# A change to a kernel

A Trainium2 kernel in raw Bass. Each change is traced through the code before it is run; then its result is given, and at the end why.

## The inputs

From the reference program:

~~~python
D_MODEL = 1024
BATCH = 1
SEQ = 512
DEPTH = 4
N_MIXERS = 3
EPS = 1e-6
N_GLA = (DEPTH + 2) // 3
N_SGU = (DEPTH + 1) // 3
N_FOX = DEPTH // 3
GLA_HEADS = 4
GLA_DK = D_MODEL // (2 * GLA_HEADS)
GLA_DV = D_MODEL // GLA_HEADS
GLA_KD = GLA_HEADS * GLA_DK
GLA_VD = GLA_HEADS * GLA_DV
GLA_RANK = 16
GLA_NORMALIZER = 16.0
GLA_CHUNK = 64
GLA_IN = 2 * GLA_KD + 2 * GLA_VD + GLA_RANK
SGU_WIDTH = D_MODEL
SGU_GROUPS = 4
SGU_GDIM = SGU_WIDTH // SGU_GROUPS
SGU_CHUNK = 128
SGU_IN = 3 * SGU_WIDTH
FOX_HEADS = 16
FOX_DH = 64
FOX_AD = FOX_HEADS * FOX_DH
FOX_BLOCK = 128
FOX_IN = 4 * FOX_AD + FOX_HEADS
FORGET_BIAS_INIT = 2.0
DEPTH_2 = 2
N_MIXERS_2 = 2
NEG_INF = -1e30
MIX_WIDTH = D_MODEL
TOK_WIDTH = 3 * MIX_WIDTH // 4
MEM_WIDTH = MIX_WIDTH // 4
DILATED_GROUPS = ((128, 1), (512, 4), (2048, 16))
ATT_HEAD_DIM = 64
ATT_HEADS = TOK_WIDTH // ATT_HEAD_DIM
HEADS_PER_GROUP = ATT_HEADS // len(DILATED_GROUPS)
BAND_BLOCK = 64
REL_BUCKETS = 32
REL_MAX_DIST = 1024
def setup_inputs(seed=0):
    out = dict(first_inputs(seed))
    for name, value in second_inputs(seed + 1).items():
        if name != "x":
            out[name + "_2"] = value
    return out
def setup_inputs(seed=0):
    import zlib
    import numpy as np
    out = dict(_drawn_inputs(seed))
    spreads = {}
    factors = {'fox_b_f': 75.176, 'dn_out_norm_2': 19.72, 'fox_g_q': 3.718, 'fox_g_k': 3.915}
    for name, (base, spread) in spreads.items():
        noise = np.random.default_rng([zlib.crc32(name.encode()), seed]).standard_normal(out[name].shape)
        drawn = base * np.exp(spread * noise) if base else spread * noise
        out[name] = jnp.asarray(drawn.astype(out[name].dtype))
    for name, factor in factors.items():
        out[name] = (out[name] * factor).astype(out[name].dtype)
    return out
~~~

## The kernel

This version passes the check below. Parts that the changes do not touch are left out, as marked.

~~~python
import itertools
from contextlib import ExitStack
import concourse.bass as bass
from concourse import mybir
F32 = mybir.dt.float32
F32R = mybir.dt.float32r
I8 = mybir.dt.int8
BF16 = mybir.dt.bfloat16
ALU = mybir.AluOpType
ACT = mybir.ActivationFunctionType
AX = mybir.AxisListType.X
P = 128
S = 512
TT = S // P
# ... lines 15 to 22 left out
GH, GDK, GDV = 4, 128, 256
# ... lines 24 to 26 left out
FH, FD = 16, 64
AH, AHG = 12, 4
DILS = (1, 4, 16)
HALF = 64
NBUCKET, MAXDIST = 32, 1024
MH, MD, ML = 4, 64, 256
NH = 6
# ... lines 34 to 41 left out
def program(nc, io, out):
    ctx = ExitStack()
    with ctx:
# ... lines 45 to 50 left out
        PS = ctx.enter_context(nc.psum_tensor("PS", [P, 8, 512], F32))
# ... lines 52 to 63 left out
        ident = sb("ident", [P, P])
        ones = sb("ones", [P, P])
        vrows = sb("vrows", [P, P])
        vcols = sb("vcols", [P, P])
        eps = sb("eps", [P, 1])
# ... lines 69 to 87 left out
        def then_dve(ins):
            own["dve"] += 1
            ins.then_inc(dve_own, 1)
            nc.vector.wait_ge(dve_own, own["dve"])
# ... lines 92 to 347 left out
        start = region("start", xn=([P, TT, D],), mod=([P, 4, 4 * BW],), pad=([P, 2, BW],), tabs=([NBUCKET + 1, 3, 512],),
                       rows=([AHG, 3, 512],), table=([NBUCKET + 1, AH],))
# ... lines 350 to 456 left out
        def pre_act_cols(q, scale, nt, place):
            for k in range(KT):
# ... lines 459 to 462 left out
                nc.scalar.activation(hf[:, k % 2, 0:nt * P], place(k), ACT.Identity, scale=scale[:, k:k + 1],
                                     bias=0.0).then_inc(q.pre.hf, 1)
# ... lines 465 to 589 left out
        def trans_act(cur, nxt, L):
            a = nc.scalar
            n0 = TT * L
            def squares(t):
# ... lines 594 to 600 left out
                a.activation(stat[:, 28 + t:29 + t], stat[:, 16 + t:17 + t], ACT.Sqrt, bias=eps[:]).then_inc(trans.sd, 1)
            def xsquares(t):
# ... lines 603 to 609 left out
                a.activation(stat[:, 8 + t:9 + t], stat[:, t:t + 1], ACT.Sqrt, bias=eps[:]).then_inc(trans.sdx, 1)
            def spread(t):
# ... lines 612 to 616 left out
                for k in range(KT):
                    ins = a.activation(tmp[:, k * P:(k + 1) * P], PS[:, 2 * t + k // 4, (k % 4) * P:(k % 4 + 1) * P],
                                       ACT.Identity, scale=nxt.scale[:, k:k + 1],
                                       bias=nxt.bias[:, k:k + 1] if nxt.bias is not None else 0.0)
# ... lines 621 to 655 left out
        def trans_dve(cur, nxt, L):
            v = nc.vector
            n0 = TT * L
            def post(t):
# ... lines 660 to 670 left out
                v.tensor_tensor(x[:, t, :], x[:, t, :], y, ALU.add).then_inc(x_done, 1)
# ... lines 672 to 712 left out
        def gla_layer(i, j):
# ... lines 714 to 762 left out
            def pe():
                pe_ = nc.tensor
                def part(b, forms, c):
# ... lines 766 to 864 left out
            def act():
# ... lines 866 to 871 left out
                a.activation(r.qT[:], PS[:, 4:8, :], ACT.Copy, scale=float(GDK) ** -0.5).then_inc(ps_evac, 1)
# ... lines 873 to 880 left out
                a.activation(z_, z_, ACT.Ln, bias=1.0).then_inc(q.lab, 1)
# ... lines 882 to 894 left out
                def squares(g):
                    a.wait_ge(q.o, g + 1)
                    for t in range(TT):
                        then_act(a.activation(ajunk[:, 0:GDV], PS[:, 5 + t // 2, (t % 2) * GDV:(t % 2 + 1) * GDV], ACT.Square,
                                              scale=float(GDV) ** -0.5, accum_out=stat[:, 40 + t:41 + t]))
                    a.activation(stat[:, 44:48], stat[:, 40:44], ACT.Sqrt, bias=eps[:]).then_inc(q.rstd, 1)
                for h, g in heads:
                    for l in range(NE):
                        c = NE * g + l
                        a.wait_ge(q.e, c + 1)
                        a.activation(r.E[:, c % 2, :], r.E[:, c % 2, :], ACT.Exp, scale=1 / 16).then_inc(q.ex, 1)
# ... lines 906 to 918 left out
                        if l == 2:
# ... lines 920 to 923 left out
                            a.activation(r.dec[:], b_(h).rearrange("p (t s) -> p t s", t=TT)[:, :, P - 1], ACT.Exp,
                                         scale=1 / 16).then_inc(q.dec, 1)
                            a.activation(r.QX[:], b_(h), ACT.Exp, scale=1 / 16).then_inc(q.dec, 1)
# ... lines 927 to 935 left out
            def pool():
                p = nc.gpsimd
                pool_mod(i + 1, 28)
                for h, g in heads:
                    p.wait_ge(q.b_done, g + 1)
                    bt = b_(h).rearrange("p (t s) -> p t s", t=TT)
                    for l in range(NE):
# ... lines 943 to 951 left out
                        if l == 0:
                            p.tensor_tensor(e.rearrange("p (t s) -> p t s", t=TT),
                                            bt[:, :, P - 1:P].to_broadcast([P, TT, P]), bt, ALU.subtract).then_inc(q.e, 1)
# ... lines 955 to 966 left out
            def dve():
# ... lines 968 to 1009 left out
                for h, g in heads:
                    def copy_level(l):
                        c = NE * g + l
                        v.wait_ge(*((q.pe_e, c + 1) if l else (q.dg, g + 1)))
                        mask = ident[:].bitcast(mybir.dt.int32) if l == 0 else lvl[:, l - 1, :]
# ... lines 1015 to 1070 left out
        def sgu_layer(i, j):
# ... lines 1072 to 1100 left out
            def pe():
# ... lines 1102 to 1107 left out
                def part(b, c0, c1):
# ... lines 1109 to 1129 left out
                t_.matmul(PS[:, 5, :], ones[:], r.wsT[:].rearrange("p g t -> p (g t)"), start=True, stop=True).then_inc(q.wsT, 1)
                part(Z0, 2, 4)
                t_.wait_ge(q.vn, TT)
# ... lines 1133 to 1136 left out
                t_.wait_ge(q.gated, 4)
# ... lines 1138 to 1140 left out
                t_.wait_ge(q.gated, KT)
            def act():
                a = nc.scalar
                for n, b in enumerate(wb):
# ... lines 1145 to 1156 left out
                    if b is V1:
                        a.wait_ge(q.st_done, 1)
                        a.activation(r.rs[:], r.mv[:, :, 1], ACT.Sqrt).then_inc(q.lsd, 1)
            def pool():
                def mask():
# ... lines 1162 to 1165 left out
            def dve():
                v = nc.vector
                def mixed(k):
# ... lines 1169 to 1173 left out
                    v.tensor_tensor(r.usT[:, k, :], r.usT[:, k, :], h, ALU.mult).then_inc(q.gated, 1)
# ... lines 1175 to 1185 left out
                v.tensor_scalar(r.mv[:, :, 1], r.mv[:, :, 1], EPS, None, ALU.add).then_inc(q.st_done, 1)
# ... lines 1187 to 1191 left out
                for t in range(TT):
                    vt = r.v[:, t, :]
                    v.tensor_scalar(vt, vt, r.mv[:, t, 0:1], r.mv[:, t, 1:2], ALU.subtract, ALU.mult).then_inc(q.vn, 1)
# ... lines 1195 to 1210 left out
                v.wait_ge(q.gated, 4)
# ... lines 1212 to 1221 left out
                v.wait_ge(q.gated, KT)
# ... lines 1223 to 1236 left out
        def norm_heads(base, n_tiles, per, bank, banks, sums, sq, tile, gain, rows_at, spread):
            nr = per * n_tiles
            W = P // per
            rr, rhi, rlo = (z[0:nr] for z in rows_at)
            def pe():
                t_ = nc.tensor
                for n in range(n_tiles):
                    t_.wait_ge(lens.sq, base.sq + n + 1)
                    t_.matmul(PS[0:nr, bank, :], sums[:, nr - per * n:2 * nr - per * n], sq(n), start=n == 0,
                              stop=n == n_tiles - 1).then_inc(lens.sum, 1)
                t_.wait_ge(lens.rows, base.rows + 1)
# ... lines 1248 to 1252 left out
            def act(src):
                for n in range(n_tiles):
                    if n >= 2:
                        nc.scalar.wait_ge(lens.sum, base.sum + n - 1)
                    nc.scalar.activation(sq(n), src(n), ACT.Square, scale=float(W) ** -0.5 if per == 2 else 1.0).then_inc(lens.sq, 1)
                nc.scalar.wait_ge(lens.sum, base.sum + n_tiles)
                nc.scalar.activation(rr, PS[0:nr, bank, :], ACT.Sqrt, bias=eps[0:nr]).then_inc(lens.root, 1)
            def dve():
                v = nc.vector
                v.wait_ge(lens.root, base.root + 1)
                then_dve(v.reciprocal(rr, rr))
                then_dve(v.tensor_copy(rhi, rr))
                v.tensor_tensor(rlo, rr, rhi.bitcast(F32), ALU.subtract).then_inc(lens.rows, 1)
# ... lines 1266 to 1270 left out
        def fox_layer(i, j):
# ... lines 1272 to 1278 left out
            r = region(f"fox{j}", qT=([P, KT, S],), kT=([P, KT, S],), v=([P, TT, D],), szT=([P, KT, S],),
                       FR=([P, 4, S],), cm=([P, P],),
                       mask=([P, P], BF16), unit=([P, P], BF16), sums=([P, 4 * FH],), gains=([P, 8],),
# ... lines 1282 to 1304 left out
            def load():
# ... lines 1306 to 1321 left out
                for h in range(FH):
                    if h >= 4:
                        sp.wait_ge(q.ttr, 2 * TT * (h // 2 - 1))
                    sp.dma_start(r.FR[:, h % 4, :], bass.AP(decay_rows.tensor, h * S, [[0, P], [1, S]])).then_inc(FR_in[h % 4], 16)
                for n in range(ob.first + NS, ob.last + 1):
                    sp_chunk(n)
            def pe():
# ... lines 1329 to 1339 left out
                def scores(u):
                    for u2 in (u, u + 1):
                        h, t = units[u2]
                        rows = slice(FD * (h % 2), FD * (h % 2) + FD)
# ... lines 1344 to 1349 left out
                    for u2 in (u, u + 1):
                        t_.matmul(PS[:, u2 % 3, t * P:n], r.unit[:], r.mask[:], start=False, stop=True).then_inc(q.sc, 1)
# ... lines 1352 to 1359 left out
                def values(u):
# ... lines 1361 to 1365 left out
                    for k in range(t + 1):
                        for u2 in (u, u + 1):
                            h = units[u2][0]
                            rows = slice(FD * (h % 2), FD * (h % 2) + FD)
# ... lines 1370 to 1383 left out
            def act():
# ... lines 1385 to 1402 left out
                a.activation(z, z, ACT.Ln, bias=1.0).then_inc(q.lz, 1)
# ... lines 1404 to 1410 left out
                for u, (h, t) in enumerate(units):
                    a.wait_ge(q.ttr, u + 1)
                    p = pb(u)[:, 0:(t + 1) * P]
                    a.activation(p, p, ACT.Exp, scale=-1.0, bias=r.st[:, u % 3, 0:1], accum_out=r.st[:, u % 3, 1:2]).then_inc(q.ex, 1)
# ... lines 1415 to 1429 left out
            def dve():
# ... lines 1431 to 1445 left out
                v.tensor_tensor_scan(r.F, r.FR[0:FH, 1, :], r.F, 0.0, ALU.mult, ALU.add).then_inc(q.F_done, 1)
# ... lines 1447 to 1449 left out
                v.tensor_copy(r.mask[:], r.cm[:]).then_inc(q.cmb, 1)
                nh.dve()
                def scale(u):
# ... lines 1453 to 1464 left out
                for u, (h, t) in enumerate(units):
# ... lines 1466 to 1471 left out
                    v.tensor_tensor_reduce(out=pb(u)[:, 0:n], in0=PS[:, u % 3, 0:n], in1=r.FR[:, h % 4, 0:n], scale=-1.0,
                                           scalar=-NEG, op0=ALU.add, op1=ALU.min, accum_out=r.st[:, u % 3, 0:1]).then_inc(q.ttr, 1)
# ... lines 1474 to 1495 left out
        def softmax_units(units, u0, s0, p0, buf):
# ... lines 1497 to 1538 left out
            def act(out_view, between=None):
# ... lines 1540 to 1549 left out
                for u, w in enumerate(units):
                    a.wait_ge(su.ttr, w.u + 1)
                    p = Pb[:, w.u % 3, 0:w.n]
                    a.activation(p, p, ACT.Exp, scale=-1.0, bias=w.nm, accum_out=w.den).then_inc(su.ex, 1)
# ... lines 1554 to 1563 left out
            def dve(between=None):
                v = nc.vector
                def scale(w):
# ... lines 1567 to 1572 left out
                for u, w in enumerate(units):
# ... lines 1574 to 1576 left out
                    v.tensor_tensor_reduce(out=Pb[:, w.u % 3, 0:w.n], in0=PS[:, w.u % 3, 0:w.n], in1=w.bias, scale=-1.0,
                                           scalar=-NEG, op0=ALU.add, op1=ALU.min, accum_out=w.nm).then_inc(su.ttr, 1)
# ... lines 1579 to 1584 left out
        def memory_units(r):
            units = []
            for pair in range(MH // 2):
                for t, e in itertools.product(range(TT), range(2)):
                    h = 2 * pair + e
                    rows = slice(MD * e, MD * e + MD)
# ... lines 1591 to 1598 left out
        def att_layer(l):
# ... lines 1600 to 1636 left out
            for pair in range(AH // 2):
                for t, e in itertools.product(range(TT), range(2)):
                    h = 2 * pair + e
                    g, hh = h // AHG, h % AHG
                    rows = slice(64 * e, 64 * e + 64)
                    if g == 0:
                        lo, hi = max(t - 1, 0), min(t + 2, TT)
                        k = r.qk[rows, 6 + h // 2, lo * P:hi * P]
                        bias = r.B0[:, hh, (lo - t + 1) * P:(hi - t + 1) * P]
                        tiles = range(lo, hi)
                    else:
                        k = ORDER[g](r.qk[rows, 6 + h // 2, :], t)
                        bias = (r.B1, r.B2)[g - 1][:, hh, :]
# ... lines 1650 to 1682 left out
            def pe():
                t_ = nc.tensor
                def part(b, forms, c0, c1):
# ... lines 1686 to 1729 left out
                def natural_order():
                    for t in range(TT):
                        mm = t_.matmul(PS[:, 7, 64 * t:64 * t + 64], hf[:, 1, t * P:(t + 1) * P], r.nd[:, :, AHG:AH, :], start=True, stop=True)
                    mm.then_inc(q.rt, 1)
# ... lines 1734 to 1761 left out
            def act():
                a = nc.scalar
                a.wait_ge(band_out, 16 * AH)
                for h in range(AH):
                    g, hh = h // AHG, h % AHG
                    dst = (r.B0, r.B1, r.B2)[g][:, hh, :]
                    off = 127 if g == 0 else 255
                    n = 3 * P if g == 0 else P
                    a.dma_start(dst, bass.AP(scr[h].tensor, off, [[511, P], [1, n]])).then_inc(q.toe, 16)
# ... lines 1771 to 1775 left out
                a.activation(dst, src, ACT.Copy, scale=0.125).then_inc(ps_evac, 1)
# ... lines 1777 to 1801 left out
                def between(u):
# ... lines 1803 to 1806 left out
                    if u == NU + 2:
                        a.wait_ge(q.e1, 1)
                        a.activation(r.Ex, r.Ex, ACT.Exp, scale=-1.0).then_inc(q.e2, 1)
# ... lines 1810 to 1817 left out
            def dve():
# ... lines 1819 to 1828 left out
                def lowest():
                    v.wait_ge(q.rt, 1)
# ... lines 1831 to 1933 left out
        def dn_layer(l):
            q = sig("dn", "conv gdve gact gcol mask gr prep eg D Dx nt at "
                    "vte qg ti head root ve rm free")
            q.nrm = lens.nrm
            UN = FH * TT + AH * TT + 2 * MH * TT
            B = Group(xm=UN, pc=UN, xe=UN, te=UN, tm=UN, ym=UN, ve=0, sd=FH * TT + 2 * MH * TT,
                                rm=0, vm=0, sm=AH // 2, rr=AH // 2, os=KT * (DEPTH + 1), kte=0)
            q.xm, q.pc, q.xe, q.te, q.tm, q.ym = su.sc, su.ttr, su.ex, su.pts, su.pt, su.pv
# ... lines 1942 to 1946 left out
            HP = NH
            NL = len(LEVELS)
            r, f_, m_, d_ = overlays(
                "dn", dict(qkvT=([P, 3 * HP, S],), szT=([P, HP, S],), oT=([P, 2, S],), low=([P, TT, 24],),
                           par=([P, 2, 12],), z=([P, TT, 12],), g=([P, TT, 12],), beta=([P, TT, 12],), nbeta=([P, TT, 12],),
                           G=([P, 2, TT, NH],), nE=([P, 2, TT, NH],), L=([P, TT, 12],), eL=([P, TT, 12],),
                           kd=([P, TT, 12],), eps=([P, 1],), tri=([P, 2, P],), cm=([P, 2, P],), zr=([P, P], F32R), sums=([P, 4 * NH],)),
                dict(xn=([P, 2, D],), raw=([P, 2, D],)),
# ... lines 1955 to 1961 stand in the diff
            q.xn = region("dnx", xn=([P, TT, D],)).xn
            mem_raw, mem_n = f_.raw[:], f_.xn[:]
            tile = lambda n: r.qkvT[:, HP * (n % 2) + n // 2, :]
            nh = norm_heads(Group(sq=L0, sum=2 * L0, root=1, rows=1, nrm=L0), 2 * NH, 1, 2, (0, 1), r.sums,
                            lambda n: d_.AT[:, 0, n % 2, :], tile, lambda n: 1.0 if n % 2 else float(P) ** -0.5,
                            (d_.TT[:, 0, 0, :], hT_hi[:, 5, :], hT_lo[:, 5, :]),
                            lambda n: identr[0:2 * NH, n:n + 1].to_broadcast([2 * NH, P]))
# ... lines 1969 to 1977 left out
            q.modulated, q.scale, q.bias = None, vcol("mix_pre", KT), None
# ... lines 1979 to 1987 left out
            def cs(c):
                return slice(c * P, (c + 1) * P)
# ... lines 1990 to 1998 left out
            def invert_pe(h, lv, hop):
# ... lines 2000 to 2002 left out
                if hop < 2:
                    t_.wait_ge(q.pc, joined(h, lv - 1, g))
                    if lv == 1 and g == 0:
                        t_.wait_ge(q.te, B.te + h + 1)
                    for c in (2 * g, 2 * g + 1):
                        mm = t_.matmul(PS[:, g, P * (c % 2):P * (c % 2) + P], NT[:, cs(c)], mixed(Tm, lv, c), start=True, stop=True)
                    if lv < NL - 1:
                        for c in (2 * g, 2 * g + 1):
                            mm = t_.matmul(PS[:, g, 256 + P * (c % 2):256 + P * (c % 2) + P], M[:, cs(c)], mixed(TTh, lv, c),
                                           start=True, stop=True)
                    mm.then_inc(q.xm, 1)
                else:
                    t_.wait_ge(q.xe, B.xe + nth(h, lv, g))
# ... lines 2016 to 2020 left out
                        mm = t_.matmul(PS[:, 2 + g, 256 + P * (c % 2):256 + P * (c % 2) + P], XZ[:, g, P * (c % 2):P * (c % 2) + P],
                                       mixed(TTh, lv, c), start=True, stop=True)
                    mm.then_inc(q.ym, 1)
            def decay_pe(n, d):
                t_ = nc.tensor
# ... lines 2026 to 2032 stand in the diff
                mm.then_inc(q.gr, 1)
            def products_pe(n, m):
                t_ = nc.tensor
                if m == 0:
                    t_.wait_ge(q.eg, 2 * n + 2)
                for c in range(TT):
                    mm = t_.matmul(PS[:, (7, 4)[m], cs(c)], r.qkvT[:, HP + n, cs(c)], r.qkvT[:, (HP + n, n)[m], cs(c)], start=True, stop=True)
                mm.then_inc(q.prep, 1)
            def rows_pe(n, m):
                t_ = nc.tensor
                if m:
                    t_.wait_ge(q.vte, n + 1)
# ... lines 2045 to 2050 stand in the diff
                for c in range(TT):
                    mm = t_.transpose(PS[:, 7, cs(c)], NTs[n % 2][:, cs(c)], ident[:])
                mm.then_inc(q.tm, 1)
            def recur_pe(h, c, hop):
                t_ = nc.tensor
                for d in range(2):
                    cc = cs(c if d == 0 else TT - 1 - c)
                    i = (TT * h + c) * 2 + d
                    j = ((TT - 1) * h + c - 1) * 2 + d
# ... lines 2060 to 2066 stand in the diff
                        if c:
                            t_.wait_ge(q.sd, B.sd + j + 1)
                            t_.matmul(PS[:, 4 + d, 0:P], r.qkvT[:, HP + h, cc], d_.S[:, d, :], start=True, stop=True).then_inc(q.rm, 1)
                            qg = r.qkvT[:, h, cc] if d == 0 else d_.qg[:, h % 2, cc]
                            t_.matmul(PS[:, 6, cc], d_.S[:, d, :], qg, start=False, stop=False)
                    elif hop == 1:
                        if c:
                            t_.wait_ge(q.rr, B.rr + j + 1)
                        elif d == 0:
                            t_.wait_ge(q.pc, joined(h, NL - 1, 1))
                            t_.wait_ge(q.at, 2 * h + 2)
                            t_.wait_ge(q.kte, B.kte + h + 1)
                        rhs = d_.r[:, d, :] if c else d_.v[:, h % 2, cc]
                        t_.matmul(PS[:, 4 + d, P:2 * P], d_.TT[:, h % 2, 1 - d, cc], rhs, start=True, stop=True).then_inc(q.vm, 1)
                    else:
                        t_.wait_ge(q.ve, B.ve + i + 1)
                        if c < TT - 1:
                            kd = r.qkvT[:, 2 * HP + h, cc] if d == 0 else d_.ks[:, h % 2, cc]
                            t_.matmul(PS[:, 4 + d, 2 * P:3 * P], kd, d_.vn[:, d, :], start=True, stop=True).then_inc(q.sm, 1)
                        mm = t_.matmul(PS[:, 6, cc], d_.vn[:, d, :], d_.AT[:, h % 2, d, cc], start=False, stop=c == TT - 1 and d == 1)
                        if c == TT - 1 and d == 1:
                            mm.then_inc(q.head, 1)
            def pe():
# ... lines 2090 to 2106 left out
                t_.wait_ge(q.mask, 4)
                for d in range(2):
                    t_.matmul(PS[:, 7, 24 * d:24 * d + 24], r.tri[:, d, :], r.g[:, :, NH * d:NH * d + NH], start=True, stop=True)
                t_.matmul(PS[:, 7, 48:96], ones[:], r.g[:], start=True, stop=True).then_inc(q.gcol, 1)
                mem.pe([(q.mask, 4)])
# ... lines 2112 to 2114 left out
                decay_pe(0, 0)
                decay_pe(0, 1)
                t_.wait_ge(q.nrm, L0 + 2 * NH)
# ... lines 2118 to 2122 left out
                for h in range(NH + 1):
                    n = h + 1
                    for lv in range(1, NL):
                        for hop in range(4):
                            if h < NH:
# ... lines 2128 to 2133 stand in the diff
                                if lv == 5 and hop == 1:
                                    products_pe(n, 1)
                                    rows_pe(n, 0)
# ... lines 2137 to 2151 stand in the diff
            def act():
                a = nc.scalar
                for n, b in zip(kinds, wb):
                    act_feed(ahead(b))
                    a.wait_ge(w_used, b.last + 1)
# ... lines 2157 to 2165 left out
                    elif n == 5:
                        dst, src = evac_pair(b, 0, 4, r.szT[:, 2:6, :])
                        a.activation(dst, src, ACT.Silu).then_inc(ps_evac, 1)
                    else:
                        a.activation(m_.qm[:], PS[:, s:s + 2, :], ACT.Copy, scale=0.125).then_inc(ps_evac, 1)
# ... lines 2171 to 2176 left out
                a.activation(r.g[:], r.g[:], ACT.Ln, bias=1.0).then_inc(q.gact, 1)
# ... lines 2178 to 2191 left out
                def decay_act(n, d):
# ... lines 2193 to 2196 left out
                    a.activation(d_.eb[:] if d else ajunk[:], PS[:, 7, :], ACT.Exp).then_inc(q.eg, 1)
                    a.activation(decay(n, d), decay(n, d), ACT.Exp).then_inc(q.Dx, 1)
                def values_act(n):
                    a.wait_ge(q.prep, 4 * n + 3)
                    a.activation(d_.v[:, n % 2, :], PS[:, 5, :], ACT.Copy).then_inc(q.vte, 1)
                def upright_act(n):
                    a.wait_ge(q.tm, B.tm + n + 1)
                    a.wait_ge(q.at, 2 * n + 1)
                    a.activation(Ms[n % 2], PS[:, 7, :], ACT.Copy).then_inc(q.te, 1)
                def keys_act(n):
                    a.wait_ge(q.prep, 4 * n + 4)
                    for d in range(2):
                        kd = (r.qkvT[:, 2 * HP + n, :], d_.ks[:, n % 2, :])[d]
                        for c in range(TT):
                            ins = a.activation(kd[:, cs(c)], PS[:, 5, cs(c)], ACT.Identity,
                                               scale=r.kd[:, c, NH * d + n:NH * d + n + 1])
                    ins.then_inc(q.kte, 1)
                def recur_act(k, step):
                    for d in range(2):
                        c = step if d == 0 else TT - 1 - step
                        a.wait_ge(q.vm, B.vm + (TT * k + step) * 2 + d + 1)
                        a.activation(d_.vn[:, d, :], PS[:, 4 + d, P:2 * P], ACT.Identity,
                                     scale=r.beta[:, c, NH * d + k:NH * d + k + 1]).then_inc(q.ve, 1)
# ... lines 2220 to 2224 left out
                for h in range(NH + 1):
                    n = h + 1
                    for lv in range(1, NL):
                        if h < NH:
                            for g in range(2):
                                m = 512 if lv < NL - 1 else 256
                                a.wait_ge(q.xm, B.xm + nth(h, lv, g))
# ... lines 2232 to 2234 left out
                        if n < NH:
                            if lv == 2 or lv == 3:
                                decay_act(n, lv - 2)
                            if lv == 5:
                                values_act(n)
# ... lines 2240 to 2253 stand in the diff
                p.wait_ge(*q.region_free)
                p.dma_start(r.par[:, 0, :], bass.AP(io["dn_a_log_2"].tensor, 0, [[0, P], [1, 12]])).then_inc(mem_x.landed, 16)
                p.dma_start(r.par[:, 1, :], bass.AP(io["dn_dt_bias_2"].tensor, 0, [[0, P], [1, 12]])).then_inc(mem_x.landed, 16)
                p.dma_start(mem_raw, io["mem_2"].rearrange("a (t p) d -> p (a t) d", p=P)).then_inc(mem_x.landed, 16)
                p.memset(r.eps[:], EPS)
                p.memset(m_.zero[:], 0.0)
                p.memset(m_.mst[:], 0.0).then_inc(q.mask, 1)
# ... lines 2261 to 2263 left out
                ins.then_inc(q.mask, 1)
                for d, sgn in ((0, 1), (1, -1)):
# ... lines 2266 to 2269 left out
                    p.affine_select(out=r.cm[:, d, :], in_=r.cm[:, d, :], compare_op=ALU.is_ge, fill=NEG, base=0,
                                    pattern=[[sgn, P]], channel_multiplier=-sgn).then_inc(q.mask, 1)
                p.wait_ge(su.po, 10)
                for n in range(NH):
                    if n >= 2:
                        p.wait_ge(q.xm, B.xm + nth(n - 2, NL - 1, 1))
                    for d in range(2):
                        ins = p.tensor_copy(Tms[n % 2][:, d, :].rearrange("p (c s) -> p c s", c=TT),
# ... lines 2278 to 2284 stand in the diff
                        ins = p.tensor_copy(d_.TT[:, n % 2, d, :].rearrange("p (c s) -> p c s", c=TT),
                                            ident[:].unsqueeze(1).to_broadcast([P, TT, P]))
                    ins.then_inc(q.ti, 1)
                    p.wait_ge(q.eg, 2 * n + 2)
                    p.wait_ge(q.nrm, L0 + 2 * n + 1)
                    p.tensor_tensor(d_.qg[:, n % 2, :], d_.eb[:], r.qkvT[:, n, :], ALU.mult).then_inc(q.qg, 1)
# ... lines 2291 to 2293 left out
            def dve():
# ... lines 2295 to 2297 left out
                for n, b in zip(kinds, wb):
# ... lines 2299 to 2303 left out
                    for tap in (2, 0, 1, 3, 4):
                        o = tap - CONV // 2
                        lo, hi = max(0, -o), S - max(0, o)
# ... lines 2307 to 2325 left out
                for d in range(2):
                    v.tensor_tensor(r.z[:, :, NH * d:NH * d + NH], r.low[:, :, 12 * d:12 * d + NH],
                                    r.par[:, 1:2, NH * d:NH * d + NH].to_broadcast([P, TT, NH]), ALU.add).then_inc(q.gdve, 1)
# ... lines 2329 to 2332 left out
                then_dve(v.scalar_tensor_tensor(out=r.g[:], in0=r.z[:], scalar=0.0, in1=r.g[:], op0=ALU.max, op1=ALU.add))
                v.tensor_scalar(r.nbeta[:], r.beta[:], -1.0, None, ALU.mult)
                v.scalar_tensor_tensor(out=r.g[:], in0=r.g[:], scalar=-1.0, in1=r.par[:, 0:1, :].to_broadcast([P, TT, 12]),
# ... lines 2336 to 2342 left out
                for d in range(2):
                    ins = v.tensor_tensor(r.kd[:, :, NH * d:NH * d + NH], r.L[:, :, NH * d:NH * d + NH], r.G[:, d, :, :], ALU.subtract)
# ... lines 2345 to 2350 left out
                v.wait_ge(q.nrm, L0 + 2 * NH)
                def decay_dve(n, d):
                    v.wait_ge(q.gr, 2 * n + d + 1)
                    for c in range(TT):
                        ins = v.scalar_tensor_tensor(out=decay(n, d)[:, cs(c)], in0=PS[:, 7, cs(c)],
# ... lines 2356 to 2391 stand in the diff
                    for g in range(2):
                        v.wait_ge(q.ym, B.ym + nth(h, lv, g))
                        new = [PS[:, 2 + g, m:m + 256].rearrange("p (c b h s) -> p c b h s", c=2, h=2, s=s) for m in (0, 256)]
                        if lv < NL - 1:
                            v.copy_predicated(mixed(Tms[h % 2], lv, 2 * g, 2), mask, new[0])
                        v.copy_predicated(mixed(d_.TT[:, h % 2], lv, 2 * g, 2), mask, new[1]).then_inc(q.pc, 1)
                def residual_dve(k, step):
                    for d in range(2):
                        c = step if d == 0 else TT - 1 - step
                        v.wait_ge(q.rm, B.rm + ((TT - 1) * k + step - 1) * 2 + d + 1)
                        v.scalar_tensor_tensor(out=d_.r[:, d, :], in0=PS[:, 4 + d, 0:P], scalar=r.nE[:, d, c, k:k + 1],
                                               in1=d_.v[:, k % 2, cs(c)], op0=ALU.mult, op1=ALU.add).then_inc(q.rr, 1)
                def state_dve(k, step):
                    for d in range(2):
                        c = step if d == 0 else TT - 1 - step
                        j = ((TT - 1) * k + step) * 2 + d
                        v.wait_ge(q.sm, B.sm + j + 1)
                        new = PS[:, 4 + d, 2 * P:3 * P]
                        if step == 0:
                            v.tensor_copy(d_.S[:, d, :], new).then_inc(q.sd, 1)
                        else:
                            v.wait_ge(q.sd, B.sd + j - 1)
                            v.scalar_tensor_tensor(out=d_.S[:, d, :], in0=d_.S[:, d, :],
                                                   scalar=r.eL[:, c, NH * d + k:NH * d + k + 1], in1=new,
                                                   op0=ALU.mult, op1=ALU.add).then_inc(q.sd, 1)
# ... lines 2417 to 2462 stand in the diff
                    v.tensor_tensor(hT_lo[:, 6 + n, :], r.oT[:, n, :], hT_hi[:, 6 + n, :].bitcast(F32), ALU.subtract).then_inc(q.os, 1)
            return Group(q=q, load=load, pe=pe, act=act, pool=pool, dve=dve)
        LAYER = [lambda: gla_layer(0, 0), lambda: sgu_layer(1, 0), lambda: fox_layer(2, 0),
                 lambda: gla_layer(3, 1), lambda: att_layer(4), lambda: ffn_layer(5, 0),
                 lambda: dn_layer(6), lambda: ffn_layer(7, 1)]
# ... lines 2468 to 2547 left out
~~~

## The check

Each version is built for the chip and then run in the instruction-level simulator with its race detector on. The run must end, and the outputs must be finite and agree with the reference within bounds. A version can fail by a data race, a semaphore race, a deadlock, NaN or inf, wrong values, a read of memory that it has not written, or a refusal by the build. The simulator fills memory that was never written with NaN and refuses most reads of bytes that still belong to an earlier tile. The race detector takes semaphore waits and drains, with what follows from them, as order. Queue order serves between TensorE's matmuls and transposes, except in the row-tile case below; on another engine it does not order a compute instruction's write after an earlier compute instruction's read, whatever the distance. It also counts as data races, when nothing orders them, two engines on one PSUM bank and 32-partition quadrant, reads included; two matmuls from different row tiles of one tiling mode into one bank and quadrant; and two Pool instructions in which different Q7 cores both read or both write the same 16 partitions, the cores being counted from each operand's start partition. A wait on an engine's compute instruction covers its earlier compute instructions. Most reads of SBUF or PSUM bytes last written under another tensor's name are refused, padding included.

## Change 1, to the kernel above

~~~diff
--- before.py
+++ after.py
@@ -1955,7 +1955,7 @@
                 dict(hi=([P, KT, ML], F32R), lo=([P, KT, ML], F32R), qm=([P, 2, S],), mk=([P, 2, ML],), mv=([P, 2, ML],), zero=([P, ML],), P=([P, 3, ML],),
                      PT=([P, 2, ML],), mst=([P, 4, 4],)),
                 dict(v=([P, 2, S],), TT=([P, 2, 2, S],), AT=([P, 2, 2, S],), qg=([P, 2, S],), ks=([P, 2, S],),
-                     W=([P, S],), eb=([P, S],), S=([P, 2, P],), r=([P, 2, P],), vn=([P, 2, P],), sq=([P, S],)))
+                     W=([P, S],), eb=([P, S],), S=([P, 2, P],), r=([P, 2, P],), vn=([P, 2, P],), sq=([P, S],), rt=([P, TT],)))
             NTs, Ms = (d_.W[:], hT_a[:, 5, :]), (hT_b[:, 4, :], hT_b[:, 5, :])
             Tms, XZ = (hT_a[:, 6:8, :], hf), hT_b[:, 6:8, :]
             decay = lambda n, d: hT_a[:, 4, :] if d else Ms[n % 2]
@@ -2026,7 +2026,7 @@
                 if d:
                     t_.wait_ge(q.eg, 2 * n + 1)
                 elif n >= 3:
-                    t_.wait_ge(q.root, 2 * n - 4)
+                    t_.wait_ge(q.free, 2 * n - 4)
                 for c in range(TT):
                     mm = t_.matmul(PS[:, 7, cs(c)], r.g[:, c, NH * d + n:NH * d + n + 1].to_broadcast([P, P]),
                                    r.tri[:, d, :], start=True, stop=True)
@@ -2045,6 +2045,20 @@
                 for c in range(TT):
                     mm = t_.transpose(PS[:, 5, cs(c)], r.qkvT[:, (2 * HP + n, HP + n)[m], cs(c)], ident[:])
                 mm.then_inc(q.prep, 1)
+            def sums_pe(k):
+                t_ = nc.tensor
+                t_.wait_ge(q.root, 3 * k + 1)
+                for c in range(TT):
+                    mm = t_.matmul(PS[:, 0, 256 + c:257 + c], d_.sq[:, cs(c)], ones[:, 0:1], start=True, stop=True)
+                mm.then_inc(q.head, 1)
+            def spread_pe(k):
+                t_ = nc.tensor
+                t_.wait_ge(q.root, 3 * k + 3)
+                if k < NH - 2:
+                    t_.wait_ge(q.te, B.te + k + 3)
+                for c in range(TT):
+                    mm = t_.matmul(PS[:, 7, cs(c)], d_.rt[:, c:c + 1].to_broadcast([P, P]), ident[:], start=True, stop=True)
+                mm.then_inc(q.head, 1)
             def upright_pe(n):
                 t_ = nc.tensor
                 t_.wait_ge(q.nt, n + 1)
@@ -2060,7 +2074,7 @@
                     if hop == 0:
                         if c == 0 and d == 0:
                             if h:
-                                t_.wait_ge(q.free, h)
+                                t_.wait_ge(q.free, 2 * h - 1)
                             t_.matmul(PS[:, 6, :], r.zr[0:1, :], r.zr[0:1, 0:1].to_broadcast([1, S]), start=True, stop=False)
                         if c == 1 and d == 0:
                             t_.wait_ge(q.qg, 2 * h + 2)
@@ -2128,6 +2142,10 @@
                                 invert_pe(h, lv, hop)
                             if h and lv <= TT and hop:
                                 recur_pe(h - 1, lv - 1, hop - 1)
+                            if h >= 2 and lv == 1 and hop == 1:
+                                spread_pe(h - 2)
+                            if h and lv == 6 and hop == 1:
+                                sums_pe(h - 1)
                             if n < NH:
                                 if lv == 4 and hop == 2:
                                     products_pe(n, 0)
@@ -2137,15 +2155,12 @@
                                 if lv == 6 and hop == 1:
                                     rows_pe(n, 1)
                         if n < NH:
-                            if lv == 2 or lv == 3:
-                                decay_pe(n, lv - 2)
+                            if lv == 1 or lv == 2:
+                                decay_pe(n, lv - 1)
                             if lv == 5:
                                 upright_pe(n)
-                        if h and lv == 6:
-                            t_.wait_ge(q.root, 2 * h - 1)
-                            if n < NH:
-                                t_.wait_ge(q.te, B.te + n + 1)
-                            t_.matmul(PS[:, 7, :], ones[:], d_.sq[:], start=True, stop=True).then_inc(q.head, 1)
+                    if h == NH:
+                        spread_pe(h - 1)
                 t_.wait_ge(q.os, B.os + KT)
             def conv_done(n):
                 return 20 * (n + 1) if n < 4 else 90
@@ -2240,14 +2255,14 @@
                             if lv == 6:
                                 upright_act(n)
                                 keys_act(n)
+                        if h and lv == 6:
+                            a.wait_ge(q.head, 3 * h - 1)
+                            a.activation(d_.rt[:], PS[:, 0, 256:256 + TT], ACT.Sqrt, scale=1.0 / P, bias=r.eps[:]).then_inc(q.root, 1)
                         if h and lv == TT:
-                            a.wait_ge(q.head, 2 * h - 1)
+                            a.wait_ge(q.head, 3 * h - 2)
                             if h > 1:
                                 a.wait_ge(q.os, B.os + h - 1)
                             a.activation(d_.sq[:], PS[:, 6, :], ACT.Square).then_inc(q.root, 1)
-                        if h and lv == 6:
-                            a.wait_ge(q.head, 2 * h)
-                            a.activation(d_.sq[:], PS[:, 7, :], ACT.Sqrt, scale=1.0 / P, bias=r.eps[:]).then_inc(q.root, 1)
             def pool():
                 p = nc.gpsimd
                 pool_gain(l, io["norm_mix_post_2"][1:2])
@@ -2278,7 +2293,7 @@
                                             ident[:].unsqueeze(1).to_broadcast([P, TT, P]))
                     ins.then_inc(q.ti, 1)
                     if n >= 2:
-                        p.wait_ge(q.head, 2 * n - 3)
+                        p.wait_ge(q.head, 3 * n - 5)
                     elif n == 0:
                         p.wait_ge(q.nrm, L0 + 1)
                     for d in range(2):
@@ -2356,36 +2371,38 @@
                                                      scalar=r.G[:, d, c, n:n + 1], in1=r.cm[:, d, :],
                                                      op0=ALU.subtract, op1=ALU.add)
                     ins.then_inc(q.D, 1)
-                def weigh_dve(n):
+                def weigh_dve(n, d):
                     W = NTs[n % 2]
-                    v.wait_ge(q.Dx, 2 * n + 1)
+                    v.wait_ge(q.Dx, 2 * n + d + 1)
                     for c in range(TT):
-                        ins = v.tensor_scalar(W[:, cs(c)], decay(n, 0)[:, cs(c)], r.nbeta[:, c, n:n + 1], None, ALU.mult)
+                        if d == 0:
+                            ins = v.tensor_scalar(W[:, cs(c)], decay(n, 0)[:, cs(c)], r.nbeta[:, c, n:n + 1], None, ALU.mult)
+                        else:
+                            ins = v.scalar_tensor_tensor(out=W[:, cs(c)], in0=decay(n, 1)[:, cs(c)],
+                                                         scalar=r.nbeta[:, c, NH + n:NH + n + 1], in1=W[:, cs(c)],
+                                                         op0=ALU.mult, op1=ALU.add)
                     then_dve(ins)
-                    v.wait_ge(q.Dx, 2 * n + 2)
-                    for c in range(TT):
-                        ins = v.scalar_tensor_tensor(out=W[:, cs(c)], in0=decay(n, 1)[:, cs(c)],
-                                                     scalar=r.nbeta[:, c, NH + n:NH + n + 1], in1=W[:, cs(c)],
-                                                     op0=ALU.mult, op1=ALU.add)
-                    then_dve(ins)
-                def products_dve(n):
+                def keys_dve(n):
                     v.wait_ge(q.prep, 4 * n + 1)
                     v.tensor_tensor(NTs[n % 2], NTs[n % 2], PS[:, 7, :], ALU.mult).then_inc(q.nt, 1)
+                def queries_dve(n):
                     v.wait_ge(q.prep, 4 * n + 2)
                     for d in range(2):
                         v.tensor_tensor(d_.AT[:, n % 2, d, :], decay(n, d), PS[:, 4, :], ALU.mult).then_inc(q.at, 1)
-                def neighbours_dve(n):
+                def neighbours_dve(n, side):
                     mask = lvl[:, 0, :].rearrange("p (b h) -> p b h", h=2).unsqueeze(1).to_broadcast([P, TT, P // 2, 2])
-                    v.wait_ge(q.ti, 2 * n + 2)
-                    v.wait_ge(q.nt, n + 1)
+                    if side == 0:
+                        v.wait_ge(q.ti, 2 * n + 2)
+                        v.wait_ge(q.nt, n + 1)
+                        into, off = d_.TT[:, n % 2], NTs[n % 2]
+                    else:
+                        v.wait_ge(q.te, B.te + n + 1)
+                        into, off = Tms[n % 2], Ms[n % 2]
                     for e in range(2):
-                        rows = d_.TT[:, n % 2, e, :].rearrange("p (c b h) -> p c b h", c=TT, h=2)[:, :, :, e]
-                        v.copy_predicated(rows, mask[:, :, :, e], NTs[n % 2].rearrange("p (c b h) -> p c b h", c=TT, h=2)[:, :, :, e])
-                    v.wait_ge(q.te, B.te + n + 1)
-                    for e in range(2):
-                        rows = Tms[n % 2][:, e, :].rearrange("p (c b h) -> p c b h", c=TT, h=2)[:, :, :, e]
-                        ins = v.copy_predicated(rows, mask[:, :, :, e], Ms[n % 2].rearrange("p (c b h) -> p c b h", c=TT, h=2)[:, :, :, e])
-                    ins.then_inc(q.pc, 1)
+                        rows = into[:, e, :].rearrange("p (c b h) -> p c b h", c=TT, h=2)[:, :, :, e]
+                        ins = v.copy_predicated(rows, mask[:, :, :, e], off.rearrange("p (c b h) -> p c b h", c=TT, h=2)[:, :, :, e])
+                    if side:
+                        ins.then_inc(q.pc, 1)
                 def level_dve(h, lv):
                     s = LEVELS[lv]
                     mask = lvl[:, lv, :].rearrange("p (b h s) -> p b h s", h=2, s=s).unsqueeze(1).to_broadcast([P, 2, P // (2 * s), 2, s])
@@ -2417,46 +2434,59 @@
                 def gate_dve(k, part):
                     gated = r.szT[:, k, :]
                     if part == 0:
-                        v.wait_ge(q.root, 2 * k + 1)
+                        v.wait_ge(q.root, 3 * k + 1)
                         v.scalar_tensor_tensor(out=gated, in0=PS[:, 6, :], scalar=conv_cols[:, NCONV - 1:NCONV],
                                                in1=gated, op0=ALU.mult, op1=ALU.mult).then_inc(q.free, 1)
                     elif part == 1:
-                        v.wait_ge(q.root, 2 * k + 2)
-                        then_dve(v.reciprocal(d_.sq[:], d_.sq[:]))
+                        v.wait_ge(q.root, 3 * k + 2)
+                        v.reciprocal(d_.rt[:], d_.rt[:]).then_inc(q.root, 1)
+                    elif part == 2:
+                        v.wait_ge(q.head, 3 * k + 3)
+                        v.wait_ge(q.free, 2 * k + 1)
+                        v.tensor_tensor(gated, gated, PS[:, 7, :], ALU.mult).then_inc(q.free, 1)
                     else:
-                        v.wait_ge(q.free, k + 1)
-                        then_dve(v.tensor_tensor(gated, gated, d_.sq[:], ALU.mult))
+                        v.wait_ge(q.free, 2 * k + 2)
                         then_dve(v.tensor_copy(hT_hi[:, k, :], gated))
                         v.tensor_tensor(hT_lo[:, k, :], gated, hT_hi[:, k, :].bitcast(F32), ALU.subtract).then_inc(q.os, 1)
                         v.wait_ge(q.os, B.os + k + 1)
                 for d in range(2):
                     decay_dve(0, d)
-                weigh_dve(0)
-                products_dve(0)
-                neighbours_dve(0)
+                for d in range(2):
+                    weigh_dve(0, d)
+                keys_dve(0)
+                queries_dve(0)
+                for side in range(2):
+                    neighbours_dve(0, side)
                 for h in range(NH + 1):
                     n, k = h + 1, h - 1
                     for lv in range(1, NL):
-                        if n < NH and (lv == 3 or lv == 4):
-                            decay_dve(n, lv - 3)
                         if h and 2 <= lv <= TT:
                             residual_dve(k, lv - 1)
-                        if h and lv == 5:
-                            gate_dve(k, 0)
+                        if h >= 2 and lv <= 2:
+                            gate_dve(k - 1, lv + 1)
+                        if n < NH:
+                            if lv == 2 or lv == 3:
+                                decay_dve(n, lv - 2)
+                            if lv == 4 or lv == 5:
+                                weigh_dve(n, lv - 4)
+                            if lv == 5:
+                                keys_dve(n)
+                            if lv == 6:
+                                neighbours_dve(n, 0)
                         if h < NH:
                             level_dve(h, lv)
                         if h and lv < TT:
                             state_dve(k, lv - 1)
-                        if h >= 2 and lv <= 2:
-                            gate_dve(k - 1, lv)
+                        if h and lv == 5:
+                            gate_dve(k, 0)
                         if n < NH:
-                            if lv == 4:
-                                weigh_dve(n)
                             if lv == 5:
-                                products_dve(n)
+                                queries_dve(n)
                             if lv == 6:
-                                neighbours_dve(n)
-                for part in (1, 2):
+                                neighbours_dve(n, 1)
+                        if h and lv == 6:
+                            gate_dve(k, 1)
+                for part in (2, 3):
                     gate_dve(NH - 1, part)
                 for n in range(2):
                     then_dve(v.tensor_copy(hT_hi[:, 6 + n, :], r.oT[:, n, :]))
~~~

### Trace

1. The hunks in order.
- Region: adds `rt=([P, TT],)` to the d_ overlay, 16 bytes a partition.
- `decay_pe`: the wait becomes `q.free, 2 * n - 4`; bank 7.
- New `sums_pe(k)` writes `PS[:, 0, 256 + c:257 + c]` from `d_.sq`. New `spread_pe(k)` writes bank 7 from `d_.rt`. Both increment `q.head`.
- `recur_pe`: `q.free, 2 * h - 1`; bank 6.
- `pe()` loop: spread at lv 1 hop 1, sums at lv 6 hop 1, decay at lv 1 and 2, the old bank 7 sum removed, a final `spread_pe(h - 1)` at h = NH.
- `act()`: Sqrt reads bank 0 columns 256:260 into `d_.rt`; Square waits `3 * h - 2`.
- `pool()`: `q.head, 3 * n - 5`.
- DVE: weigh, products and neighbours are split; gate has four parts; the loop is reordered.

2. `q.head` count. For head k the increments are recur's last matmul (3k+1), sums (3k+2) and spread (3k+3). All come from TensorE, whose matmuls complete in program order. For k = 0: recur at h=1 lv 4, sums at h=1 lv 6, spread at h=2 lv 1. Then recur of k = 1 gives 4 at h=2 lv 4. The Square at h=2 waits 3*2-2 = 4, and the Sqrt waits 3*2-1 = 5. Pool at n=2 waits 1, which is head 0's recur. At the end, head 5 gives 16, 17 and 18. The counts agree.

3. `q.root` count. Square gives 3k+1, Sqrt 3k+2 and the DVE reciprocal 3k+3. Can Square of k+1 arrive before the reciprocal of k? Square of k+1 waits head 3k+4, which follows `spread_pe(k)`, which waits root 3k+3. That closes it.

4. `q.free` count. Part 0 gives 2k+1 and part 2 gives 2k+2. Part 2 of k runs at h=k+2 lv 1, before part 0 of k+1 at lv 5 of that trip. `recur_pe` of head h waits 2h-1, part 0 of h-1: right. `decay_pe(3, 0)` waits 2, which is part 2 of head 0, the reader of bank 7 after `spread_pe(0)` in the same trip h=2. For n=5 the wait is 6, part 2 of head 2. Right.

5. Is there a cycle around bank 7? At h=2 lv 1 PE issues spread(0), which needs root 3, done by DVE at the end of h=1. DVE then runs part 2 at the start of lv 1, needing head 3, before its level work. Decay(3, 0) then has free 2. At h=5, spread(3) waits `q.te` B.te+6, which is head 5's upright copy from the h=4 trip. No cycle appears.

6. Bank 7 for `spread_pe(4)` at h=6: could it meet part 2 of head 3? Root 15 is the reciprocal of head 4, which follows that DVE read in trip h=5, and a wait covers earlier instructions. Closed. `spread_pe(5)` needs root 18, issued after part 2 of head 4. Closed.

7. `d_.rt`: ACT writes it first, DVE inverts it in place, and PE reads it. The next Sqrt waits head 3k+5, past spread(k). No stale read. `ones[:, 0:1]` and `d_.rt[:, c:c + 1].to_broadcast` have 128 rows from partition 0. With `d_.sq` stationary, the output column holds token sums per partition; spread turns them back along the row through `ident`. The arithmetic fits the old result.

8. Bank 0 before the sum. Levels run 1 to NL-1. The printed guards put gate work at lv 6, and the loops need the last level to be at least 6; masks at block sizes up to 64 in a 128 tile give NL = 7. At lv 6 `invert_pe` writes only columns 0:256 of banks 0 and 1, so 256:260 do not overlap in bytes. Does an engine still use bank 0, though? At h=1 lv 6 hop 0 PE increments `q.xm` for g=0. ACT waits `a.wait_ge(q.xm, B.xm + nth(h, lv, g))` with `m` = 256 and evacuates; the evacuating line itself is left out. PE goes to hop 1, whose printed wait is `q.pc` for lv 5, and then `sums_pe(0)` waits only `q.root, 1`, the Square of lv 4. The first wait on `q.xe` is in hop 2, after `sums_pe`. So a bank 0 write by PE beside the ACT read at lv 6 looks unordered. Part of this rests on unprinted lines, so a fully printed pair is wanted.

9. Bank 0 after the sum. ACT reads it in `a.activation(d_.rt[:], PS[:, 0, 256:256 + TT], ACT.Sqrt, ...)` at h=1 lv 6. The next PE write of bank 0 is `invert_pe(2, 1, 0)`, which writes `PS[:, g, ...]` with g=0, columns 0:512, the same bytes included. What does it wait for? `q.pc, joined(2, 0, 0)` and `q.te, B.te + 3`.
- `q.te` comes from `upright_act(2)`, which ACT issues at lv 6 before the Sqrt. It does not cover it.
- `q.pc` for head 2 comes from `neighbours_dve(2, 1)`, issued in DVE's lv 6 step before `gate_dve(0, 1)`. Only `gate_dve(0, 1)` waits `q.root, 2`, the Sqrt's increment. Later `q.pc` increments are in `level_dve(2, 1)`, which need this very matmul's product, so the wait cannot be asking for them.

10. Could another PE wait between stand in? After `sums_pe(0)` PE issues `rows_pe(2, 1)`, waiting `q.vte`, from `values_act` at lv 5, earlier than the Sqrt. Hops 2 and 3 of lv 6 wait `q.xe` for lv 6, whose copies stand before the `if n < NH` block and so before the Sqrt. `spread_pe(0)` waits root 3, which would cover the Sqrt, but it is issued at hop 1 of h=2, after hop 0's matmuls. `recur_pe` starts at hop 1 as well. Nothing orders the Sqrt read before `invert_pe(2, 1, 0)`.

11. The old code read bank 7 for this Sqrt, so bank 0 had no such reader. The Trainium skill's PSUM page says a TensorE write beside a ScalarE read of one bank and quadrant is a collision, even at disjoint columns; the check counts it as a race. In step 9 even the bytes meet.

12. The DVE split: `queries_dve` now follows `level_dve` at lv 5, and `upright_act(n)` still waits `q.at, 2 * n + 1`, so `Ms[n % 2]` is overwritten only after the d=0 query product has read it. `neighbours_dve(n, 1)` waits `q.te` after it. W keeps `then_dve` between d=0 and d=1. These close. The PE `products_pe(n, 0)` on bank 7 at lv 4 hop 2 waits `q.eg, 2n+2`; decay is drained by then.

13. Weighing: counters and values hold, and no cycle is found. The Sqrt read of bank 0 against the next head's first inversion matmul is unordered on every trip h = 1 to 4 (and also for h=5 until no inversion follows), and the sum's write beside the lv 6 evacuation is likely a second pair. The missing order is in the waits themselves, so a detector that works from semaphores should report it whatever the timing. The forecast is a data race on PSUM bank 0.

14. Correction to step 13: at h=5 no inversion follows, since h=6 is not below NH, so the second pair exists for h = 1 to 4 only.

Verdict before the run: it fails with a data race (chance of passing: 5 in 100).

### Result

The version failed with a data race.

~~~text
PsumBankConflict: PSUM bank conflict (core 0): Activation READ(PS) and the earlier PE WRITE(PS) both use PSUM bank 0, partitions 0-31, and nothing orders them: the earlier instruction is PE instruction #8828 and engine Activation is only synchronized with PE instructions through #8822.
Prior Instruction I-15522 :  PE Matmult out=[dt.float32@PS_set+259:[[4096, 128], [1, 1]]] in=[dt.float32@ones_set:[[128, 128], [1, 1]], dt.float32@dn_sq_set+384:[[512, 128], [1, 128]]] start_tensor_calc=True stop_tensor_calc=True tile_size=(128, 128) tile_position=(0, 0)  update:S[dn_head]++1
Current Instruction I-4444 : ACT Activation wait:S[su_sc]>=167 out=[dt.float32@hT_b_set+3072:[[4096, 128], [1, 256]]] in=[dt.float32@PS_set:[[4096, 128], [1, 256]], 0, 1, 0] func=ActivationFunctionType.Copy  update:S[su_ex]++1
~~~

## Trying a fix

Step 8 found it: PE #8828 is `sums_pe(0)` writing column 259 of bank 0, and I-4444 is the level 6 evacuation of columns 0:256, covered only through #8822. Bank 6 with added waits also removes the pair of step 9.

~~~diff
--- before.py
+++ after.py
@@ -2049,6 +2049,7 @@
                 t_ = nc.tensor
                 t_.wait_ge(q.root, 3 * k + 1)
+                t_.wait_ge(q.free, 2 * k + 1)
                 for c in range(TT):
-                    mm = t_.matmul(PS[:, 0, 256 + c:257 + c], d_.sq[:, cs(c)], ones[:, 0:1], start=True, stop=True)
+                    mm = t_.matmul(PS[:, 6, 256 + c:257 + c], d_.sq[:, cs(c)], ones[:, 0:1], start=True, stop=True)
                 mm.then_inc(q.head, 1)
             def spread_pe(k):
@@ -2076,4 +2077,5 @@
                             if h:
                                 t_.wait_ge(q.free, 2 * h - 1)
+                                t_.wait_ge(q.root, 3 * h - 1)
                             t_.matmul(PS[:, 6, :], r.zr[0:1, :], r.zr[0:1, 0:1].to_broadcast([1, S]), start=True, stop=False)
                         if c == 1 and d == 0:
@@ -2258,5 +2260,5 @@
                         if h and lv == 6:
                             a.wait_ge(q.head, 3 * h - 1)
-                            a.activation(d_.rt[:], PS[:, 0, 256:256 + TT], ACT.Sqrt, scale=1.0 / P, bias=r.eps[:]).then_inc(q.root, 1)
+                            a.activation(d_.rt[:], PS[:, 6, 256:256 + TT], ACT.Sqrt, scale=1.0 / P, bias=r.eps[:]).then_inc(q.root, 1)
                         if h and lv == TT:
                             a.wait_ge(q.head, 3 * h - 2)
~~~

The sum enters bank 6 after Square (`q.root` 3k+1) and gate part 0 (`q.free` 2k+1) have read it. The next head's zeroing waits for Sqrt at `q.root` 3h-1. Gate part 0 precedes the sum at level 5, so no cycle follows; no count changes. The chief risk is a fault in the reordered DVE work or in left-out lines that the first race hid. Chance of passing: 83 in 100.

The patched version passed the check.

The run confirms the cure in the simulator; the patched version was not run on a chip. It tests the hunks together, so none is proven alone. That the message pairs `sums_pe(0)` with level 6 of head 1 can be counted from printed lines, given step 8's six inversion levels (`LEVELS` is left out): the wait for 167 is `B.xm`, which is 144, plus 12 increments of head 0 and 11 of head 1. The sum gives up overlap with gate part 0. Two retained waits are implied: `q.root, 3 * k + 1` and recur's `q.free, 2 * h - 1`.

## Why change 1 failed

The Trainium skill's PSUM page calls a TensorE write beside a ScalarE read of one bank and quadrant a hardware error even at disjoint columns, so on a chip this pair would raise that error, and the read could return wrong data, whenever the two overlap. Before the change the sum stood in bank 7 behind `q.te`, after ACT's upright copy, and `decay_pe` waited `q.root, 2 * n - 4`, the Sqrt that read it.

The trace in hindsight. The forecast of a data race on bank 0 was right, and step 8 decided it. Two remarks on the trips are wrong, and neither moves the verdict. Step 13 adds h=5 for the Sqrt against the next inversion, which step 14 rightly takes back. Step 14 then calls that pair "the second pair", the name step 13 gave to the sum beside the evacuation; that one can occur for h = 1 to 5, since level 6 is still inverted at h=5. Step 13 ranked the pair that the run reported only "likely" and put the Sqrt read against `invert_pe(2, 1, 0)` first. The runs leave that other pair unsettled: the first reports only the earlier race, and the patched version lacks the pair because the Sqrt reads bank 6. Step 9's argument holds for any value of the left-out `joined` that does not deadlock, but it also assumes that lines 2000 to 2002 of `invert_pe`, left out too, hold no wait. Steps 8 and 12 lean on left-out lines: the evacuation, now confirmed by the message, and "decay is drained by then", which the passing run supports for the simulator only.

To carry over. When a PSUM result moves into a bank that other work uses, even at columns that look free, check that waits, with what follows from them, order its write and its read, either way round, against every access that another engine makes to that bank and quadrant.
